# A change to a kernel

A Trainium2 kernel in raw Bass. Each change is traced through the code before it is run; then its result is given, and at the end why.

## The inputs

From the reference program:

~~~python
D_MODEL = 2048
BATCH = 1
SEQ = 512
DEPTH = 1
GRID_W = 64
HEAD_DIM = 128
MIX_WIDTH = D_MODEL
NA_WIDTH = MIX_WIDTH // 2
DA_WIDTH = MIX_WIDTH - NA_WIDTH
NA_HEADS = NA_WIDTH // HEAD_DIM
DA_HEADS = DA_WIDTH // HEAD_DIM
DA_QK_DIM = HEAD_DIM // 2
NA_WIN_ROWS_MAX = 8
NA_WIN_COLS = 16
T5_BUCKETS = 32
T5_MAX_DIST = 128
D_FF = -(-8 * D_MODEL // (3 * 256)) * 256
Q_BLOCK = 128
EPS = 1e-6
PROJ_WIDTH = 3 * NA_WIDTH + 2 * DA_HEADS * 2 * DA_QK_DIM + DA_WIDTH
kernel_name = "hybrid_na_diffattn_adaln_block"
_drawn_inputs = setup_inputs
def setup_inputs(seed: int = 0) -> dict:
    key = jax.random.key(seed)
    ks = jax.random.split(key, 20)
    f32 = jnp.float32
    D = D_MODEL
    nrm = lambda k, shape, s: jax.random.normal(k, shape, f32) * s
    return {
        "x": nrm(ks[0], (BATCH, SEQ, D), 1.0),
        "c": nrm(ks[1], (BATCH, D), 1.0),
        "w_ada": nrm(ks[2], (DEPTH, D, 6 * D), 0.5 * D ** -0.5),
        "b_ada": nrm(ks[3], (DEPTH, 6 * D), 0.01),
        "norm1_g": 1.0 + nrm(ks[4], (DEPTH, D), 0.02),
        "w_in": nrm(ks[5], (DEPTH, D, PROJ_WIDTH), D ** -0.5),
        "na_rpb": nrm(ks[6], (DEPTH, NA_HEADS, 2 * NA_WIN_ROWS_MAX - 1, 2 * NA_WIN_COLS - 1), 0.5),
        "na_out_g": 1.0 + nrm(ks[7], (DEPTH, NA_WIDTH), 0.02),
        "da_lambda": nrm(ks[8], (DEPTH, 4, DA_QK_DIM), 0.1),
        "da_subln_g": 1.0 + nrm(ks[9], (DEPTH, HEAD_DIM), 0.02),
        "t5_table": nrm(ks[10], (T5_BUCKETS, DA_HEADS), 0.5),
        "w_out": nrm(ks[11], (DEPTH, MIX_WIDTH, D), MIX_WIDTH ** -0.5),
        "norm2_g": 1.0 + nrm(ks[12], (DEPTH, D), 0.02),
        "w_gate": nrm(ks[13], (DEPTH, D, D_FF), D ** -0.5),
        "w_up": nrm(ks[14], (DEPTH, D, D_FF), D ** -0.5),
        "w_down": nrm(ks[15], (DEPTH, D_FF, D), D_FF ** -0.5),
        "final_g": 1.0 + nrm(ks[16], (D,), 0.02),
    }
def setup_inputs(seed=0):
    import zlib
    import numpy as np
    out = dict(_drawn_inputs(seed))
    spreads = {}
    factors = {'b_ada': 3.978,
     'norm1_g': 8.0,
     'na_out_g': 8.0,
     'da_lambda': 5.745,
     'da_subln_g': 8.0,
     't5_table': 2.825,
     'norm2_g': 8.0,
     'final_g': 2.906}
    for name, (base, spread) in spreads.items():
        noise = np.random.default_rng([zlib.crc32(name.encode()), seed]).standard_normal(out[name].shape)
        drawn = base * np.exp(spread * noise) if base else spread * noise
        out[name] = __import__('jax').numpy.asarray(drawn.astype(out[name].dtype))
    for name, factor in factors.items():
        out[name] = (out[name] * factor).astype(out[name].dtype)
    return out
~~~

## The kernel

This version passes the check below. Parts that the changes do not touch are left out, as marked.

~~~python
import math
from contextlib import ExitStack
import numpy as np
import concourse.bass as bass
from concourse import mybir
from concourse.alu_op_type import AluOpType as ALU
F32 = mybir.dt.float32
F32R = mybir.dt.float32r
ACT = mybir.ActivationFunctionType
AX = mybir.AxisListType
P = 128
D = 2048
S = 512
KT = D // P
QB = S // P
NH = 16
NAH = 8
GW = 64
WIN = 16
RR, RC = 15, 31
GR = S // GW
TC = GW // QB
SUB = 8
# ... lines 24 to 29 left out
FT = FF // P
CH = 4
FC = FT // CH
HALF = KT // 2
PW = HALF * P
PH = 7
HS = S // 2
NPL = 4
FS = FT - NPL
NF = 7
PLAIN0 = (0, FT - 2 * PH)
ST0 = 2 * PH
# ... lines 42 to 46 left out
BW = 2 * (NAH - 1) * GW
RAW_A, RAW_B = 6, 4
FIRST = 2
KA, KB = 8, 6
# ... lines 51 to 61 left out
DOWN0 = STR0 + NF * FS
SHIFT = 4 * HALF
SD0 = DOWN0 + SHIFT
PD2 = SD0 + NF * HALF
PCOLS = PH * P
ORDER = ((0, 0), (0, 1), (1, 0), (1, 1))
BY_HALF = ((1, 0), (1, 1), (0, 0), (0, 1))
BY_TILE = ((0, 0), (1, 0), (0, 1), (1, 1))
RAW_OF = {(0, 0): 0, (0, 1): 2, (1, 0): 3, (1, 1): 1}
GRP0 = NH + KT // 2
# ... lines 72 to 77 stand in the diff
    large = 8 + np.floor(2 * np.log2(np.maximum(n, 1) / 8) + 1e-9).astype(int)
    b = np.where(n < 8, n, np.minimum(large, 15))
    return [int(np.argmax(b == t)) for t in range(16)] + [S]
def layer(nc, x, c, w_ada, b_ada, norm1_g, w_first, w_in, rpb, na_g, lam_p, sub_g, t5, w_out, norm2_g, w_gu, w_down,
          final_g, out):
    ctx = ExitStack()
    with ctx:
        def sb(name, cols, dt=F32, parts=P):
            return ctx.enter_context(nc.sbuf_tensor(name, [parts, cols], dt))
        def sem(name):
            return ctx.enter_context(nc.semaphore(name))
        def bank(name):
            return ctx.enter_context(nc.psum_tensor(name, [P, S], F32))
        h_at = (nc.sbuf_base + 31) // 32 * 32
        H = sb("H", 2 * KT * S, F32R)
        H_hi, H_lo = H[:, 0:KT * S], H[:, KT * S:2 * KT * S]
# ... lines 94 to 98 left out
        raw = sb("raw", RAW_A * PW)
# ... lines 100 to 128 left out
        TW = HALF * HS
# ... lines 130 to 135 left out
        T1, T2, T3 = [form_pair(f"T{i + 1}", overlay + 8 * i * TW) for i in range(3)]
        T4 = form_pair("T4", raw_at + RAW_B * PW * 4)
# ... lines 138 to 140 left out
        H_f = nc.alloc_sbuf_tensor_at("H_f", [P, KT * S], F32, offset=h_at + KT * S * 4)
# ... lines 142 to 147 left out
        PT = [[split_att[:, S * (2 * i + w):S * (2 * i + w + 1)] for w in range(2)] for i in range(2)]
# ... lines 149 to 156 left out
        first = [att[:, 1024 * s:1024 * s + 1024] for s in range(8)]
# ... lines 158 to 161 left out
        rpb_d = nc.dram_tensor("rpb_d", [2 * PAD + NAH * RR * RC], F32, kind="Internal")
        t5_d = nc.dram_tensor("t5_d", [NAH, 1024], F32, kind="Internal")
        f_d = nc.dram_tensor("f_d", [FT, P, S], F32, kind="Internal")
        keys_d = nc.dram_tensor("keys_d", [NK, P, S], F32, kind="Internal")
        PS = ctx.enter_context(nc.psum_tensor("PS", [P, 2 * S], F32))
        Pb = [bank("P0"), PS[:, 0:S]]
        Sb = [PS[:, S:2 * S], bank("S1")]
        Tb = [bank("T0"), bank("T1")]
        Ob = bank("O")
        Mb = bank("M")
        key_banks = (Pb[0], Pb[1], Sb[0], Sb[1], Tb[0], Tb[1], Ob, Mb)
        c_banks = (Sb[0], Sb[1], Tb[0], Tb[1])
        raw_in = [sem(f"raw_in{i}") for i in range(RAW_A)]
        hi_done, lo_done = sem("hi_done"), sem("lo_done")
        used = sem("used")
# ... lines 177 to 211 left out
        x_new = sem("x_new")
        t_made, h2_hi = sem("t_made"), sem("h2_hi")
        mlp_ready = sem("mlp_ready")
        gated, f_made, f_hi = sem("gated"), sem("f_made"), sem("f_hi")
        t_step, t_hi, t_lo = sem("t_step"), sem("t_hi"), sem("t_lo")
# ... lines 217 to 223 stand in the diff
        def blocks(ap):
            return ap.rearrange("p (q t) -> p q t", t=P)
        def w_parts(slot):
            if slot < 2:
                return W_hi[:, slot * PW:slot * PW + PW], W_lo[:, slot * PW:slot * PW + PW]
            return W2_hi[:, :], W2_lo[:, :]
        def form_parts(slot):
            if slot < 2:
                hi, lo = w_parts(slot)
                return hi.rearrange("p (k c) -> p k c", c=HS), lo.rearrange("p (k c) -> p k c", c=HS)
            c0 = (slot - 3) * 4 * S
            return [h[:, c0:c0 + 4 * S].rearrange("p (k c) -> p k c", c=S)[:, :, HS:S] for h in (H_hi, H_lo)]
        def raw_part(slot):
            return raw[:, slot * PW:slot * PW + PW]
        def raw_form(slot):
            return raw_part(slot).rearrange("p (k c) -> p k c", c=HS)
        def nth(f):
            return f - (NPL - 1)
        def split_no(f, a, shift=0):
            if isinstance(f, int) and f in (NPL, FT) and a == "A11":
                return (STR0 if f == NPL else SD0) + 1
# ... lines 245 to 254 stand in the diff
            return [a[:, k * S:k * S + S] for a in LAND[name]]
        RUNS = [("early", 0, 4), ("early", 4, 8), ("early", 8, 12), ("early", 12, 14),
                ("late", 0, 4), ("late", 4, 7), ("late", 7, 8), ("late", 12, 14),
                ("b1", 0, 4), ("b1", 4, 8), ("b2", 0, 4), ("b2", 4, 8),
# ... lines 259 to 265 stand in the diff
        assert len(MOVED) == 10
        def b1_part(j):
# ... lines 268 to 270 left out
        def down_no(c, i, q):
            return 4 * i + ((DOWN0, PD2)[c] + q)
        def plain_landed(slot, c, i):
            h = slot % 2
            k0, k2 = (1, 2)[h], (2, 1)[h]
            base = landings(slot, FT - 1 + GRP0)
            return 16 * k0 * i + (base + 16 * k0) if c == 0 else\
                 16 * k2 * i + (base + 16 * (k0 * HALF + HALF + k2))
        def form_landed(slot, f, shift):
            if not shift:
                return landings(slot, f + GRP0)
            return 16 * f + (landings(slot, FT - 1 + GRP0) + 16 * ((1, 2)[slot % 2] * HALF + 1 - FT))
# ... lines 283 to 335 left out
        def _(sp):
# ... lines 337 to 480 left out
            def load_tiles(slot, i, m0, t0, n):
                done = 0
                while done < n:
                    ch, k = divmod(t0 + done, FC)
                    some = min(n - done, FC - k)
                    sp.dma_start(raw[:, slot * PW + done * P:slot * PW + (done + some) * P],
                                 w_down[bass.ds((i + i if t0 == 0 else 2 * i) + (m0 + ch * KT), 1)].rearrange("a p n -> (a p) n")[:, k * P:(k + some) * P])\
                        .then_inc(raw_in[slot], 16)
                    done += some
            def load_plain(c, i, h, b):
                load_tiles(RAW_OF[h, b], i, b, PLAIN0[c] + PH * h, PH)
            def load_block(i, slot):
# ... lines 493 to 500 stand in the diff
            load_plain(0, 0, 1, 1)
# ... lines 502 to 517 stand in the diff
                load_block(i, 2)
                sp.wait_ge(summed, 4 * i + 4 * FS)
                load_block(i, 3)
                sp.wait_ge(lo_done, form_done(i, "S4"))
                load_block(i, 1)
            sp.wait_ge(lo_done, split_no(FT + HALF - 1, "S3", SHIFT))
            load_plain(1, 0, 0, 0)
            sp.wait_ge(lo_done, split_no(FT + HALF - 1, "S1", SHIFT))
            load_plain(1, 0, 0, 1)
            sp.wait_ge(summed, 4 * (FS + HALF))
# ... lines 528 to 542 left out
        def _(pe):
            def tile(bank, w, j, src_hi, src_lo, k, start, stop):
                wh, wl = w[0][:, j * P:j * P + P], w[1][:, j * P:j * P + P]
                xh, xl = src_hi[:, k * S:k * S + S], src_lo[:, k * S:k * S + S]
# ... lines 547 to 549 left out
            def piece(n, slot, bank, src_hi, src_lo, kts, last_k, between=()):
                pe.wait_ge(lo_done, n + 1)
                for j, k in enumerate(kts):
                    if j in between:
                        between[j]()
                    mm = tile(bank, w_parts(slot), j, src_hi, src_lo, k, k == 0, k == last_k)
# ... lines 556 to 782 left out
            pair(MLP0, Pb, lambda k: pe.wait_ge(mlp_ready, k + 1))
# ... lines 784 to 788 left out
            def column(src, k0, c0, step):
                return [[a[:, (k0 + j) * step + c0:(k0 + j) * step + c0 + HS] for a in src[0:2]] for j in range(HALF)]
# ... lines 791 to 801 stand in the diff
                        dst, x = (out, hi_lo(*rhs[j])) if part == "hi" else (out[:, 0, :], rhs[j][0])
                        mm = pe.matmul(dst, w, x, start=start and opens and j == 0, stop=closes and j == HALF - 1,
                                       skip_group_check=reopen)
                mm.then_inc(used, 1)
            def product_set(f, first=False):
                pe.wait_ge(gated, NPL) if first else pe.wait_ge(c11_made, nth(f) - 1)
# ... lines 808 to 830 left out
            def down_pair(c, i, banks, banks_free, where, order=ORDER, f_wait=None):
                for q, (h, b) in enumerate(order):
# ... lines 833 to 838 left out
                    wh, wl = w_parts(q % 2)
                    for j in range(PH):
                        if f_wait and b == 0:
                            pe.wait_ge(f_ready, ready_no(f_wait, PH * h + j))
                        hi, lo = wh[:, j * P:j * P + P], wl[:, j * P:j * P + P]
                        xh, xl, _ = f_home(where, PH * h + j)
                        pe.matmul(banks[b][:, :], hi, xh, start=opens and j == 0, stop=False)
                        pe.matmul(banks[b][:, :], hi, xl, start=False, stop=False)
                        mm = pe.matmul(banks[b][:, :], lo, xh, start=False, stop=closes and j == PH - 1)
                    mm.then_inc(used, 1)
            OM = (Ob, Mb)
            def added(i, count):
                return lambda b: pe.wait_ge(x_new, 2 * i + (count - 3 + b))
# ... lines 852 to 893 stand in the diff
            def split(n, slot, raw_slot, count, cols=PW, slot_free=2):
                act.wait_ge(raw_in[raw_slot], count)
                if slot_free:
                    act.wait_ge(used, n + (1 - slot_free))
                act.activation(w_parts(slot)[0][:, 0:cols], raw[:, raw_slot * PW:raw_slot * PW + cols],
                               ACT.Copy).then_inc(hi_done, 1)
# ... lines 900 to 914 left out
            def take_v4(p, kind):
                if kind == "na":
                    last = NSUB - 1
                    dst, src = key_subs(vT, False), key_subs(Pb[1][:, :], True)
# ... lines 919 to 1156 left out
            def split_gu(f, j, slot_free=2):
                split(MLP0 + 4 * f + j, j % 2, j, landings(j, f + GRP0), slot_free=slot_free)
            def t_high_half(u):
# ... lines 1160 to 1172 stand in the diff
            for f in range(1, NPL):
                for j in range(1, 4):
                    split_gu(f, j)
                    if 3 * f - 4 + j < HALF:
                        t_high_half(3 * f - 4 + j)
                act.wait_ge(used, MLP0 + 4 * f + 2)
                act.wait_ge(f_made, f)
                act.activation(gate, Pb[0][:, :], ACT.Silu).then_inc(gated, 1)
# ... lines 1181 to 1198 left out
            def product_set(f, first=False, last=False):
# ... lines 1200 to 1206 left out
                if last:
                    split_down(0, 0, 0, slot_free=5)
# ... lines 1209 to 1214 stand in the diff
            product_set(NPL, True)
            with act.Fori(NPL + 1, FT - 1) as f:
                product_set(f)
            def tile_high(parts):
                act.activation(parts[0], parts[2], ACT.Copy).then_inc(f_hi, 1)
# ... lines 1220 to 1226 stand in the diff
            def b2_high(j):
                f_landed(act, "b2", j)
                tile_high(b2_part(j))
            def split_down(c, i, q, order=ORDER, slot_free=2):
                slot = RAW_OF[order[q]]
                split(down_no(c, i, q), q % 2, slot, plain_landed(slot, c, i), PCOLS, slot_free)
            def t_high_down(u):
# ... lines 1234 to 1249 stand in the diff
            f_high("late", 4, 5, 6)
            split_down(0, 1, 2, BY_HALF)
# ... lines 1252 to 1255 left out
            for i in range(2, 6):
                split_down(0, i, 1, BY_HALF)
                t_high_down(2 * i - 4)
# ... lines 1259 to 1290 stand in the diff
                    split_loaded(f + 1, "A11", form_no(f, 3, SHIFT), SHIFT)
# ... lines 1292 to 1308 stand in the diff
                    split_down(1, i, q)
                split_down(1, i + 1, 0)
# ... lines 1311 to 1315 left out
        def _(dve):
            def split(n, slot, raw_slot, cols=PW):
                dve.wait_ge(hi_done, n + 1)
                hi, lo = w_parts(slot)
                dve.tensor_tensor(lo[:, 0:cols], raw[:, raw_slot * PW:raw_slot * PW + cols], hi[:, 0:cols].bitcast(F32),
                                  ALU.subtract).then_inc(lo_done, 1)
# ... lines 1322 to 1327 left out
            def ada(p, form, v):
                u, _ = ada_of(p, form)
# ... lines 1330 to 1665 left out
            def update_x(m, bank, g0, n_used):
                dve.wait_ge(used, n_used)
                xm = X[:, bass.ds(m * S, S)]
                dve.scalar_tensor_tensor(xm, bank[:, :], mod[:, bass.ds(m + g0, 1)], xm, ALU.mult, ALU.add)\
                    .then_inc(x_new, 1)
# ... lines 1671 to 1744 left out
            def make_t(u):
# ... lines 1746 to 1752 left out
                dve.tensor_tensor(T1[2][:, half], b11, b12, ALU.subtract).then_inc(t_step, 1)
                dve.wait_ge(t_step, s0 + 2)
                dve.tensor_tensor(T3[2][:, half], b22, b12, ALU.subtract).then_inc(t_step, 1)
                dve.wait_ge(t_step, s0 + 3)
                dve.tensor_tensor(T2[2][:, half], b22, T1[2][:, half], ALU.add).then_inc(t_step, 1)
                dve.wait_ge(t_step, s0 + 5)
                dve.tensor_tensor(T4[2][:, half], T2[2][:, half], b21, ALU.subtract).then_inc(t_step, 1)
            def t_low(u):
                half = slice(u * HS, u * HS + HS)
# ... lines 1762 to 1770 stand in the diff
            def sum_3(f, shift=0):
                dve.wait_ge(raw_in[2], form_landed(2, f, shift))
                add_raw(0, 0, 2)
            def sum_1(f, shift=0):
                dve.wait_ge(raw_in[3], form_landed(3, f, shift))
                add_raw(2, 2, 3)
            def sum_2(f):
                dve.wait_ge(summed, 4 * f - (4 * NPL - 2))
                add_raw(3, 3, 0)
            def sum_4(f):
                dve.wait_ge(summed, 4 * f - (4 * NPL - 3))
                add_raw(1, 1, 3)
# ... lines 1783 to 1806 left out
            def u_2(f, shift=0):
                dve.wait_ge(used, form_no(f, 3, shift))
                dve.wait_ge(p1_kept, nth(f))
                dve.tensor_tensor(p1s, Tb[0][:, 0:S], p1s, ALU.subtract).then_inc(u_made, 1)
            def u_2_fold(f):
                dve.wait_ge(u_made, 4 * f - (4 * NPL - 1))
                dve.tensor_tensor(u2, p1s[:, 0:HS], p1s[:, HS:S], ALU.add).then_inc(u_made, 1)
            def u_3a(f, shift=0):
                dve.wait_ge(used, form_no(f, 4, shift))
                dve.wait_ge(u_made, 4 * f - (4 * NPL - 2))
                dve.tensor_tensor(u3, u2, Sb[1][:, 0:HS], ALU.subtract).then_inc(u_made, 1)
            def u_3b(f):
                dve.wait_ge(u_made, 4 * f - (4 * NPL - 3))
                dve.tensor_tensor(u3, u3, Sb[1][:, HS:S], ALU.subtract).then_inc(u_made, 1)
# ... lines 1821 to 1843 left out
            def product_set(f, first=False, last=False):
# ... lines 1845 to 1862 left out
                u_3b(f)
                split_form(f, "S4")
# ... lines 1865 to 1870 stand in the diff
                    split_form(f + 1, "A22")
                    sum_2(f + 1)
# ... lines 1873 to 1877 left out
            def tile_low(parts, n):
                dve.wait_ge(f_hi, n)
# ... lines 1880 to 1886 stand in the diff
                tile_low(b2_part(j), ready_no("b2", j))
            def split_down(c, i, q, order=ORDER):
                split(down_no(c, i, q), q % 2, RAW_OF[order[q]], PCOLS)
            def add_down(c, i, b, order=ORDER):
                q = max(n for n in range(4) if order[n][1] == b)
                bank = Tb[b] if isinstance(i, int) and i % 2 else (Ob, Mb)[b]
                update_x(2 * i + b, bank, 5 * KT, down_no(c, i, q) + 1)
            def make_t_down(u):
# ... lines 1895 to 1897 left out
                dve.tensor_tensor(T1[2][:, half], b11, b12, ALU.subtract).then_inc(t_step, 1)
                dve.tensor_tensor(T3[2][:, half], b22, b12, ALU.subtract).then_inc(t_step, 1)
                dve.wait_ge(t_step, s0 + 1)
                dve.tensor_tensor(T2[2][:, half], b22, T1[2][:, half], ALU.add).then_inc(t_step, 1)
                dve.wait_ge(t_step, s0 + 3)
                dve.tensor_tensor(T4[2][:, half], T2[2][:, half], b21, ALU.subtract).then_inc(t_step, 1)
            def t_low_down(u):
                half = slice(u * HS, u * HS + HS)
# ... lines 1906 to 1923 stand in the diff
            f_low("late", 0, 1, 2, 3)
            split_down(0, 1, 1, BY_HALF)
# ... lines 1926 to 1933 left out
            dve.wait_ge(used, down_no(0, 2, 0))
            for i in range(2, 6):
# ... lines 1936 to 1938 left out
                    t_low_down(2 * i - 5)
                split_down(0, i, 2, BY_HALF)
# ... lines 1941 to 1966 stand in the diff
            def add_x(xp, part, f, b):
                return dve.scalar_tensor_tensor(xp, part, mod[:, bass.ds(2 * f + (5 * KT - 2 * FT + b), 1)], xp,
                                                ALU.mult, ALU.add)
            def x_11a(f):
                dve.wait_ge(used, form_no(f, 6, SHIFT))
                add_x(x_part(f, 0, 0), Pb[0][:, 0:HS], f, 0).then_inc(b_kept, 1)
            def x_11b(f):
                dve.wait_ge(b_kept, nth(f))
                add_x(x_part(f, 0, 0), Pb[0][:, HS:S], f, 0).then_inc(c11_made, 1)
            def x_12a(f):
                dve.wait_ge(used, form_no(f, 7, SHIFT))
                add_x(x_part(f, 0, 1), Sb[0][:, 0:HS], f, 0).then_inc(c12_made, 1)
            def c_12(f):
                dve.wait_ge(u_made, 4 * f - (4 * NPL - 4))
                dve.wait_ge(x_new, 2 * f + (2 * KT - 2 * FT))
                dve.tensor_tensor(gate_b, Sb[0][:, HS:S], u2, ALU.subtract).then_inc(c12_made, 1)
            def x_12b(f):
                dve.wait_ge(c12_made, 2 * f - (2 * NPL - 2))
                add_x(x_part(f, 0, 1), gate_b, f, 0).then_inc(x_new, 1)
# ... lines 1986 to 2010 stand in the diff
                if last:
                    split(PD2 - 1, 0, 0, PCOLS)
                else:
                    split_form(f + 1, "A11", SHIFT)
# ... lines 2015 to 2021 stand in the diff
                x_11b(f)
                if not last:
# ... lines 2024 to 2044 stand in the diff
                    update_x(2 * i + b, banks[b], 5 * KT, down_no(1, i, 2 + b) + 1)
            def plain_pair(i, banks):
# ... lines 2047 to 2065 left out
        def _(pool):
# ... lines 2067 to 2081 left out
            for t in range(16):
                lo, hi = starts[t], starts[t + 1]
# ... lines 2084 to 2116 left out
            def da_bias(a):
                src = bass.AP(t5_d, 0, [[1024, NAH], [1, P], [1, BW]])
# ... lines 2119 to 2153 left out
            with pool.Fori(0, KT - 1) as m:
                pool.wait_ge(x_new, m + 1)
                add_square(m, m + NAH)
# ... lines 2157 to 2177 stand in the diff
                src = f_d.ap()[ST0 + u:ST0 + u + HALF + 1:HALF].rearrange("t p n -> p t n")
# ... lines 2179 to 2199 stand in the diff
            with pool.Fori(0, KT - 1) as m:
                pool.wait_ge(x_new, m + (UPDATES * KT + 1))
                add_square(m, m + (NAH + KT - 1))
# ... lines 2203 to 2242 left out
~~~

## The check

Each version is built for the chip and then run in the instruction-level simulator with its race detector on. The run must end, and the outputs must be finite and agree with the reference within bounds. A version can fail by a data race, a semaphore race, a deadlock, NaN or inf, wrong values, a read of memory that it has not written, or a refusal by the build. The simulator fills memory that was never written with NaN and refuses most reads of bytes that still belong to an earlier tile.

## Change 1, to the kernel above

~~~diff
--- before.py
+++ after.py
@@ -72,6 +72,8 @@
 PAD = 64
 SPLIT_NO = {"A11": 0, "A22": 2, "S3": 3, "S2": 4, "S1": 5, "A12": 6, "S4": 8}
 FORM_SLOT = {"A11": 0, "A22": 1, "S2": 0, "S3": 3, "S1": 4, "A12": 1, "S4": 3}
+FIRST_SLOT = {"A11": 0, "A22": 4, "A12": 3, "S3": 1, "S2": 0, "S1": 4, "S4": 4}
+FIRST_NO = {"A22": 1, "A12": 2, "A11": 3, "S3": 4, "S2": 5, "S1": 6, "S4": 8}
 FORM_RAW = {"A11": 0, "A22": 3, "S2": 3, "S3": 0, "S1": 2, "A12": 1, "S4": 1}
 def bucket_starts():
     n = np.arange(S)
@@ -217,7 +219,7 @@
         summed, p1_kept, b_kept, u_made = sem("summed"), sem("p1_kept"), sem("b_kept"), sem("u_made")
         c11_made, c12_made, c2_made, silu_made = sem("c11_made"), sem("c12_made"), sem("c2_made"), sem("silu_made")
         f_stored, f_ready = sem("f_stored"), sem("f_ready")
-        f_in = [sem(f"f_in{i}") for i in range(7)]
+        early_in, f_in = [sem(f"early_in{i}") for i in range(2)], [sem(f"f_in{i}") for i in range(7)]
         e_in = [sem(f"e_in{i}") for i in range(2)]
         dve_passed, pool_passed = sem("dve_passed"), sem("pool_passed")
         y_made, y_out = sem("y_made"), sem("y_out")
@@ -245,10 +247,15 @@
             return NF * f + (STR0 - NF * NPL + SPLIT_NO[a] + shift)
         def form_no(f, i, shift=0):
             return NF * f + (STR0 - NF * NPL + i + shift)
-        LAND = {"T2": T2, "T3": T3, "H": (H_hi, H_lo, H_f), "T1": T1}
-        EARLY = (("T2", 0), ("T2", 1), ("T2", 2), ("T2", 3), ("T3", 0), ("T3", 1), ("T3", 2), ("T3", 3),
-                 ("H", 4), ("H", 5), ("H", 6), ("H", 7), ("T1", 0), ("T1", 1))
+        LAND = {"T2": T2, "T3": T3, "T4": T4, "H": (H_hi, H_lo, H_f), "T1": T1}
+        IN_H = (("H", 4), ("H", 5), ("H", 6), ("H", 7))
+        EARLY = (("T4", 0), ("T4", 1), ("T4", 2), ("T4", 3), ("T2", 0), ("T2", 1), ("T2", 2), ("T2", 3)) + IN_H\
+            + (("T3", 0), ("T3", 1))
         LATE = tuple(("H", k) for k in (8, 9, 10, 11, 12, 13, 14, 0, 4, 5, 6, 7, 1, 2))
+        LAST = (("T2", 0), ("T2", 1), ("T2", 2), ("T2", 3), ("T3", 0), ("T3", 1), ("T3", 2), ("T3", 3)) + IN_H\
+            + (("T1", 0), ("T1", 1))
+        HOMES = {"early": EARLY, "late": LATE, "last": LAST}
+        ENDING = [(i, h, b) for h in (1, 0) for i in (HALF - 2, HALF - 1) for b in range(2)]
         MOVED = tuple(j for j in range(2 * PH) if EARLY[j] != LATE[j])
         def f_home(where, j):
             name, k = where[j]
@@ -259,7 +266,22 @@
                 ("last", 0, 4), ("last", 4, 8), ("last", 8, 12), ("last", 12, 14)]
         def f_landed(eng, kind, j):
             r = [k == kind and j0 <= j < j1 for k, j0, j1 in RUNS].index(True)
-            eng.wait_ge(f_in[r % 7], 16 * (r // 7 + 1))
+            eng.wait_ge(early_in[r], 16) if r < 2 else eng.wait_ge(f_in[r % 7], 16 * (r // 7 + (r % 7 >= 2)))
+        def load_f(eng, r, n_used):
+            kind, j0, j1 = RUNS[r]
+            n = j1 - j0
+            t0 = {"early": 0, "late": 0, "b1": ST0, "b2": ST0 + HALF, "last": PLAIN0[1]}[kind] + j0
+            eng.wait_ge(used, n_used)
+            eng.wait_ge(f_stored, 16 * (t0 + n))
+            src = f_d.ap()[t0:t0 + n].rearrange("t p n -> p t n")
+            if kind in ("b1", "b2"):
+                k = j0 + (HALF if kind == "b2" else 0)
+                land, width = H_f[:, k * S:(k + n) * S], HS if kind == "b1" else S
+            else:
+                name, k = HOMES[kind][j0]
+                land, width = LAND[name][2][:, k * S:(k + n) * S], S
+            eng.dma_start(land.rearrange("p (t n) -> p t n", n=S)[:, :, 0:width], src[:, :, 0:width])\
+                .then_inc(early_in[r] if r < 2 else f_in[r % 7], 16)
         def ready_no(kind, j):
             return {"early": 1 + j, "late": 2 * PH + 1 + (MOVED.index(j) if kind == "late" else 0), "b1": 25 + j // 4,
                     "b2": 27 + j // 2, "last": 31 + j}[kind]
@@ -493,8 +515,10 @@
                 load_tiles(slot, i, slot // 2, ST0 + HALF * (slot % 2), HALF)
             sp.wait_ge(lo_done, split_no(FT - 1, "S3"))
             load_plain(0, 0, 0, 0)
+            load_f(sp, 0, DOWN0 - 5)
             sp.wait_ge(lo_done, split_no(FT - 1, "S1"))
             load_plain(0, 0, 0, 1)
+            load_f(sp, 1, DOWN0 - 4)
             sp.wait_ge(summed, 4 * FS)
             load_plain(0, 0, 1, 0)
             sp.wait_ge(lo_done, split_no(FT - 1, "S4"))
@@ -502,16 +526,27 @@
             for q in range(4):
                 sp.wait_ge(lo_done, down_no(0, 0, q) + 1)
                 load_plain(0, 1, *ORDER[q])
-            with sp.Fori(2, HALF) as i:
+            with sp.Fori(2, HALF - 1) as i:
                 for q in range(4):
                     sp.wait_ge(lo_done, down_no(0, i, q - 3))
                     load_plain(0, i, *BY_HALF[q])
-            for q, slot in enumerate((3, 1, 0, 2)):
-                sp.wait_ge(lo_done, SD0 - 3 + q)
-                load_block(0, slot)
+            for n, (i, h, b) in enumerate(ENDING):
+                sp.wait_ge(lo_done, SD0 - 7 + n)
+                if i < HALF - 1:
+                    load_plain(0, i + 1, h, b)
+                else:
+                    load_block(0, RAW_OF[h, b])
             def form_done(i, a):
                 return NF * i + (SD0 - NF + SPLIT_NO[a])
-            with sp.Fori(1, HALF) as i:
+            sp.wait_ge(lo_done, SD0 + FIRST_NO["S3"])
+            load_block(1, 0)
+            sp.wait_ge(summed, 4 * FS + 4)
+            load_block(1, 3)
+            sp.wait_ge(lo_done, SD0 + FIRST_NO["S1"])
+            load_block(1, 2)
+            sp.wait_ge(lo_done, SD0 + FIRST_NO["S4"])
+            load_block(1, 1)
+            with sp.Fori(2, HALF) as i:
                 sp.wait_ge(lo_done, form_done(i, "S3"))
                 load_block(i, 0)
                 sp.wait_ge(lo_done, form_done(i, "S1"))
@@ -791,11 +826,12 @@
             Hs = (H_hi, H_lo)
             B11, B21, B22 = column(Hs, 0, 0, S), column(Hs, HALF, 0, S), column(Hs, HALF, HS, S)
             T1c, T2c, T3c, T4c = [column(t, 0, 0, HS) for t in (T1, T2, T3, T4)]
-            def form(f, a, bank, rhs, start=True, reopen=False, low_first=False, shift=0):
-                wh, wl = form_parts(FORM_SLOT[a])
+            def form(f, a, bank, rhs, start=True, reopen=False, low_first=False, shift=0, first=False):
+                wh, wl = form_parts((FIRST_SLOT if first else FORM_SLOT)[a])
+                made = SD0 + FIRST_NO[a] if first else split_no(f, a, shift)
                 out = bank[:, 0:S].rearrange("p (w c) -> p w c", w=2)
                 for part in ("lo", "hi") if low_first else ("hi", "lo"):
-                    pe.wait_ge(hi_done if part == "hi" else lo_done, split_no(f, a, shift))
+                    pe.wait_ge(hi_done if part == "hi" else lo_done, made)
                     opens, closes = part == ("lo" if low_first else "hi"), part == ("hi" if low_first else "lo")
                     for j in range(HALF):
                         w = (wh if part == "hi" else wl)[:, j // 2, (j % 2) * P:(j % 2) * P + P]
@@ -852,42 +888,54 @@
             down_pair(0, 0, OM, lambda b: pe.wait_ge(u_made, 4 * FS - 3), EARLY, f_wait="early")
             down_pair(0, 1, Tb, lambda b: pe.wait_ge(u_made, 4 * FS - 3), EARLY, BY_HALF)
             pe.wait_ge(f_ready, 2 * PH + len(MOVED))
-            with pe.Fori(1, HALF // 2) as j:
+            with pe.Fori(1, HALF // 2 - 1) as j:
                 down_pair(0, 2 * j, OM, added(2 * j, KT), LATE, BY_HALF)
                 down_pair(0, 2 * j + 1, Tb, added(2 * j + 1, KT), LATE, BY_HALF)
+            for n, (i, h, b) in enumerate(ENDING):
+                if h == 1:
+                    added(i, KT)(b)
+                pe.wait_ge(lo_done, SD0 - 7 + n)
+                bank, (wh, wl) = (Tb if i % 2 else OM)[b], w_parts(n % 2)
+                for j in range(PH):
+                    hi, lo = wh[:, j * P:j * P + P], wl[:, j * P:j * P + P]
+                    xh, xl, _ = f_home(LATE, PH * h + j)
+                    pe.matmul(bank[:, :], hi, xh, start=h == 1 and j == 0, stop=False, skip_group_check=True)
+                    pe.matmul(bank[:, :], hi, xl, start=False, stop=False, skip_group_check=True)
+                    mm = pe.matmul(bank[:, :], lo, xh, start=False, stop=h == 0 and j == PH - 1, skip_group_check=True)
+                mm.then_inc(used, 1)
             def down_set(f, first=False):
                 pe.wait_ge(c11_made, nth(f) - 1)
                 if first:
                     pe.wait_ge(f_ready, ready_no("b1", 4))
-                form(f, "A11", Pb[0], B11, reopen=True, shift=SHIFT)
+                form(f, "A11", Pb[0], B11, reopen=True, shift=SHIFT, first=first)
                 pe.wait_ge(c2_made, 2 * f - 2 * NPL)
                 if first:
                     pe.wait_ge(t_lo, 8 * HALF)
-                form(f, "A22", Pb[1], T4c, shift=SHIFT)
+                form(f, "A22", Pb[1], T4c, shift=SHIFT, first=first)
                 pe.wait_ge(u_made, 4 * f - (4 * NPL + 3))
                 if first:
                     pe.wait_ge(x_new, 2 * KT)
-                form(f, "S2", Tb[0], T2c, shift=SHIFT)
+                form(f, "S2", Tb[0], T2c, shift=SHIFT, first=first)
                 pe.wait_ge(u_made, 4 * f - 4 * NPL)
-                form(f, "S3", Sb[1], T3c, shift=SHIFT)
+                form(f, "S3", Sb[1], T3c, shift=SHIFT, first=first)
                 pe.wait_ge(c12_made, 2 * f - 2 * NPL)
-                form(f, "S1", Sb[0], T1c, reopen=True, shift=SHIFT)
+                form(f, "S1", Sb[0], T1c, reopen=True, shift=SHIFT, first=first)
                 pe.wait_ge(p1_kept, nth(f))
                 if first:
                     pe.wait_ge(f_ready, ready_no("b2", 6))
-                form(f, "A12", Pb[0], B21, start=False, reopen=True, low_first=True, shift=SHIFT)
+                form(f, "A12", Pb[0], B21, start=False, reopen=True, low_first=True, shift=SHIFT, first=first)
                 pe.wait_ge(c2_made, 2 * f - (2 * NPL - 2))
-                form(f, "S4", Sb[0], B22, start=False, reopen=True, shift=SHIFT)
+                form(f, "S4", Sb[0], B22, start=False, reopen=True, shift=SHIFT, first=first)
             down_set(FT, True)
             with pe.Fori(FT + 1, FT + HALF) as f:
                 down_set(f)
-            down_pair(1, 0, OM, lambda b: pe.wait_ge(x_new, 2 * KT + 2 * HALF - 2), EARLY, f_wait="last")
-            down_pair(1, 1, Tb, lambda b: pe.wait_ge(x_new, 3 * KT), EARLY)
+            down_pair(1, 0, OM, lambda b: pe.wait_ge(x_new, 2 * KT + 2 * HALF - 2), LAST, f_wait="last")
+            down_pair(1, 1, Tb, lambda b: pe.wait_ge(x_new, 3 * KT), LAST)
             with pe.Fori(1, HALF // 2 - 1) as j:
-                down_pair(1, 2 * j, OM, added(2 * j, 3 * KT), EARLY)
-                down_pair(1, 2 * j + 1, Tb, added(2 * j + 1, 3 * KT), EARLY)
-            down_pair(1, HALF - 2, OM, added(HALF - 2, 3 * KT), EARLY)
-            down_pair(1, HALF - 1, Tb, added(HALF - 1, 3 * KT), EARLY, BY_TILE)
+                down_pair(1, 2 * j, OM, added(2 * j, 3 * KT), LAST)
+                down_pair(1, 2 * j + 1, Tb, added(2 * j + 1, 3 * KT), LAST)
+            down_pair(1, HALF - 2, OM, added(HALF - 2, 3 * KT), LAST)
+            down_pair(1, HALF - 1, Tb, added(HALF - 1, 3 * KT), LAST, BY_TILE)
             token_sum(2)
         @block.scalar
         def _(act):
@@ -1160,13 +1208,13 @@
                 for i, t in enumerate((T1, T3, T2, T4)):
                     act.wait_ge(t_step, 6 * u + 3 + i)
                     act.activation(t[0][:, u * HS:u * HS + HS], t[2][:, u * HS:u * HS + HS], ACT.Copy).then_inc(t_hi, 1)
-            def split_form(f, a, what, value, free):
+            def split_form(f, a, what, value, free, slots=FORM_SLOT):
                 act.wait_ge(what, value)
                 act.wait_ge(used, free)
-                act.activation(form_parts(FORM_SLOT[a])[0], raw_form(FORM_RAW[a]), ACT.Copy).then_inc(hi_done, 1)
-            def split_loaded(f, a, free, shift=0):
+                act.activation(form_parts(slots[a])[0], raw_form(FORM_RAW[a]), ACT.Copy).then_inc(hi_done, 1)
+            def split_loaded(f, a, free, shift=0, slots=FORM_SLOT):
                 slot = FORM_RAW[a]
-                split_form(f, a, raw_in[slot], form_landed(slot, f, shift), free)
+                split_form(f, a, raw_in[slot], form_landed(slot, f, shift), free, slots)
             split_gu(1, 0, 4)
             act.wait_ge(used, MLP0 + 3)
             act.activation(gate, Pb[0][:, :], ACT.Silu).then_inc(gated, 1)
@@ -1209,6 +1257,8 @@
                 else:
                     split_loaded(f + 1, "A11", form_no(f, 3))
                 split_form(f, "S4", summed, 4 * f + (4 - 4 * NPL), form_no(f, 4))
+                if last:
+                    f_high("early", 0, 1, 2)
                 keep_11(f)
                 if not last:
                     split_loaded(f + 1, "A22", form_no(f, 6))
@@ -1220,7 +1270,7 @@
             def f_high(kind, *js):
                 for j in js:
                     f_landed(act, kind, j)
-                    tile_high(f_home(LATE if kind == "late" else EARLY, j))
+                    tile_high(f_home(HOMES[kind], j))
             def b1_high(j):
                 f_landed(act, "b1", j)
                 tile_high(b1_part(j))
@@ -1234,16 +1284,18 @@
                 for i, t in enumerate((T1, T3, T2, T4)):
                     act.wait_ge(t_step, T_DONE + 4 * u + 1 + i)
                     act.activation(t[0][:, u * HS:u * HS + HS], t[2][:, u * HS:u * HS + HS], ACT.Copy).then_inc(t_hi, 1)
+            def split_ending(n):
+                i, h, b = ENDING[n]
+                slot = RAW_OF[h, b]
+                split(SD0 - 8 + n, n % 2, slot, plain_landed(slot, 0, i), PCOLS)
             product_set(FT - 1, last=True)
-            f_high("early", 0, 1)
+            f_high("early", 3)
             split_down(0, 0, 1, slot_free=3)
-            f_high("early", 2, 3, 4, 5)
+            f_high("early", 4, 5, 6, 7)
             silu(FT - 1)
-            f_high("early", 6, 7)
             split_down(0, 0, 2)
-            f_high("early", 8, 9, 10)
+            f_high("early", 8, 9, 10, 11, 12, 13)
             split_down(0, 0, 3)
-            f_high("early", 11, 12, 13)
             split_down(0, 1, 0, BY_HALF)
             f_high("late", 0, 1, 2, 3)
             split_down(0, 1, 1, BY_HALF)
@@ -1259,32 +1311,26 @@
                 split_down(0, i, 2, BY_HALF)
                 split_down(0, i, 3, BY_HALF)
                 t_high_down(2 * i - 3)
-                split_down(0, i + 1, 0, BY_HALF)
-            for q in range(1, 4):
-                split_down(0, HALF - 2, q, BY_HALF)
-            for q in range(4):
-                split_down(0, HALF - 1, q, BY_HALF)
+                split_ending(0) if i == 5 else split_down(0, i + 1, 0, BY_HALF)
+            for n in range(1, 6):
+                split_ending(n)
+            split_loaded(FT, "A22", SD0 - 4, SHIFT, FIRST_SLOT)
+            split_loaded(FT, "A12", SD0 - 4, SHIFT, FIRST_SLOT)
+            split_ending(6)
             b1_high(0)
-            split_loaded(FT, "A11", SD0 - 1, SHIFT)
             b1_high(4)
-            split_loaded(FT, "A22", SD0, SHIFT)
+            split_ending(7)
+            split_loaded(FT, "A11", SD0 - 1, SHIFT, FIRST_SLOT)
             def keep_p1_down(f):
                 act.wait_ge(used, form_no(f, 1, SHIFT))
                 act.wait_ge(c12_made, 2 * f - 2 * NPL)
                 act.activation(p1s, Pb[0][:, 0:S], ACT.Copy).then_inc(p1_kept, 1)
-            def down_set(f, first=False, last=False):
+            def down_set(f, last=False):
                 split_form(f, "S3", summed, 4 * f + (1 - 4 * NPL), form_no(f, 0, SHIFT))
                 split_form(f, "S2", summed, 4 * f + (3 - 4 * NPL), form_no(f, 1, SHIFT))
-                if first:
-                    b2_high(0)
-                    b2_high(2)
                 split_form(f, "S1", summed, 4 * f + (2 - 4 * NPL), form_no(f, 0, SHIFT))
                 keep_p1_down(f)
-                if first:
-                    b2_high(4)
                 split_loaded(f, "A12", form_no(f, 2, SHIFT), SHIFT)
-                if first:
-                    b2_high(6)
                 if last:
                     split_down(1, 0, 0, slot_free=5)
                 else:
@@ -1292,17 +1338,26 @@
                 split_form(f, "S4", summed, 4 * f + (4 - 4 * NPL), form_no(f, 4, SHIFT))
                 if not last:
                     split_loaded(f + 1, "A22", form_no(f, 6, SHIFT), SHIFT)
-            down_set(FT, first=True)
+            def first_set(f):
+                split_form(f, "S3", summed, 4 * f + (1 - 4 * NPL), SD0, FIRST_SLOT)
+                split_form(f, "S2", summed, 4 * f + (3 - 4 * NPL), SD0 + 1, FIRST_SLOT)
+                keep_p1_down(f)
+                split_form(f, "S1", summed, 4 * f + (2 - 4 * NPL), SD0 + 2, FIRST_SLOT)
+                for j in range(0, HALF, 2):
+                    b2_high(j)
+                split_loaded(f + 1, "A11", SD0 + 3, SHIFT)
+                split_form(f, "S4", summed, 4 * f + (4 - 4 * NPL), SD0 + 5, FIRST_SLOT)
+                split_loaded(f + 1, "A22", SD0 + 4, SHIFT)
+            first_set(FT)
             with act.Fori(FT + 1, FT + HALF - 1) as f:
                 down_set(f)
             down_set(FT + HALF - 1, last=True)
-            f_high("last", 0, 1)
+            f_high("last", 0, 1, 2, 3)
             split_down(1, 0, 1, slot_free=3)
-            f_high("last", 2, 3, 4, 5, 6, 7)
+            f_high("last", 4, 5, 6, 7)
             split_down(1, 0, 2)
-            f_high("last", 8, 9, 10)
+            f_high("last", 8, 9, 10, 11, 12, 13)
             split_down(1, 0, 3)
-            f_high("last", 11, 12, 13)
             split_down(1, 1, 0)
             with act.Fori(1, HALF - 1) as i:
                 for q in range(1, 4):
@@ -1762,9 +1817,9 @@
                 for i, (hi, lo, full) in enumerate((T1, T3, T2, T4)):
                     dve.wait_ge(t_hi, 4 * u + i + 1)
                     dve.tensor_tensor(lo[:, half], full[:, half], hi[:, half].bitcast(F32), ALU.subtract).then_inc(t_lo, 1)
-            def split_form(f, a, shift=0):
-                dve.wait_ge(hi_done, split_no(f, a, shift))
-                hi, lo = form_parts(FORM_SLOT[a])
+            def split_form(f, a, shift=0, first=False):
+                dve.wait_ge(hi_done, SD0 + FIRST_NO[a] if first else split_no(f, a, shift))
+                hi, lo = form_parts((FIRST_SLOT if first else FORM_SLOT)[a])
                 dve.tensor_tensor(lo, raw_form(FORM_RAW[a]), hi.bitcast(F32), ALU.subtract).then_inc(lo_done, 1)
             def add_raw(dst, a, b):
                 dve.tensor_tensor(raw_part(dst), raw_part(a), raw_part(b), ALU.add).then_inc(summed, 1)
@@ -1865,6 +1920,8 @@
                 c_2(f)
                 if not last:
                     sum_3(f + 1)
+                if last:
+                    f_low("early", 0, 1, 2)
                 c_11(f)
                 if not last:
                     sum_1(f + 1)
@@ -1880,7 +1937,7 @@
                 dve.tensor_tensor(parts[1], parts[2], parts[0].bitcast(F32), ALU.subtract).then_inc(f_ready, 1)
             def f_low(kind, *js):
                 for j in js:
-                    tile_low(f_home(LATE if kind == "late" else EARLY, j), ready_no(kind, j))
+                    tile_low(f_home(HOMES[kind], j), ready_no(kind, j))
             def b1_low(j):
                 tile_low(b1_part(j), ready_no("b1", j))
             def b2_low(j):
@@ -1906,18 +1963,23 @@
                 for i, (hi, lo, full) in enumerate((T1, T3, T2, T4)):
                     dve.wait_ge(t_hi, 4 * (HALF + u) + i + 1)
                     dve.tensor_tensor(lo[:, half], full[:, half], hi[:, half].bitcast(F32), ALU.subtract).then_inc(t_lo, 1)
+            def split_ending(n):
+                _, h, b = ENDING[n]
+                split(SD0 - 8 + n, n % 2, RAW_OF[h, b], PCOLS)
+            def add_ending(n):
+                i, _, b = ENDING[n]
+                update_x(2 * i + b, (Tb if i % 2 else (Ob, Mb))[b], 5 * KT, SD0 - 7 + n)
             product_set(FT - 1, last=True)
-            f_low("early", 0, 1)
+            f_low("early", 3)
             split_down(0, 0, 1)
-            f_low("early", 2, 3, 4, 5)
+            f_low("early", 4, 5, 6)
             c_12a(FT - 1)
             c_12b(FT - 1)
-            f_low("early", 6, 7)
+            f_low("early", 7)
             f_product(FT - 1)
             split_down(0, 0, 2)
-            f_low("early", 8, 9, 10)
+            f_low("early", 8, 9, 10, 11, 12, 13)
             split_down(0, 0, 3)
-            f_low("early", 11, 12, 13)
             split_down(0, 1, 0, BY_HALF)
             add_down(0, 0, 0)
             add_down(0, 0, 1)
@@ -1941,26 +2003,25 @@
                 split_down(0, i, 3, BY_HALF)
                 make_t_down(2 * i - 3)
                 t_low_down(2 * i - 4)
-                split_down(0, i + 1, 0, BY_HALF)
+                split_ending(0) if i == 5 else split_down(0, i + 1, 0, BY_HALF)
                 add_down(0, i, 0, BY_HALF)
                 add_down(0, i, 1, BY_HALF)
-            split_down(0, HALF - 2, 1, BY_HALF)
+            split_ending(1)
             t_low_down(HALF - 1)
-            split_down(0, HALF - 2, 2, BY_HALF)
-            split_down(0, HALF - 2, 3, BY_HALF)
-            split_down(0, HALF - 1, 0, BY_HALF)
-            add_down(0, HALF - 2, 0, BY_HALF)
-            add_down(0, HALF - 2, 1, BY_HALF)
-            for q in range(1, 4):
-                split_down(0, HALF - 1, q, BY_HALF)
+            for n in range(2, 6):
+                split_ending(n)
+            split_form(FT, "A22", SHIFT, True)
+            split_form(FT, "A12", SHIFT, True)
+            split_ending(6)
+            add_ending(4)
             b1_low(0)
-            add_down(0, HALF - 1, 0, BY_HALF)
-            split_form(FT, "A11", SHIFT)
             b1_low(4)
+            split_ending(7)
+            add_ending(5)
+            add_ending(6)
+            split_form(FT, "A11", SHIFT, True)
             sum_3(FT, SHIFT)
             sum_1(FT, SHIFT)
-            add_down(0, HALF - 1, 1, BY_HALF)
-            split_form(FT, "A22", SHIFT)
             sum_2(FT)
             def x_part(f, b, half):
                 return X[:, bass.ds(f * (2 * S) + (b * S + half * HS - 2 * FT * S), HS)]
@@ -1986,25 +2047,39 @@
             def x_2(f):
                 dve.wait_ge(c2_made, 2 * f - (2 * NPL - 2))
                 add_x(X[:, bass.ds(f * (2 * S) + (S - 2 * FT * S), S)], ftile, f, 1).then_inc(x_new, 1)
-            def down_set(f, first=False, last=False):
+            def first_set(f):
+                split_form(f, "S3", SHIFT, True)
+                add_ending(7)
+                split_form(f, "S2", SHIFT, True)
+                sum_4(f)
+                split_form(f, "S1", SHIFT, True)
+                b2_low(0)
+                u_2(f, SHIFT)
+                b2_low(2)
+                u_2_fold(f)
+                b2_low(4)
+                u_3a(f, SHIFT)
+                b2_low(6)
+                u_3b(f)
+                split_form(f + 1, "A11", SHIFT)
+                c_2(f, SHIFT)
+                split_form(f, "S4", SHIFT, True)
+                sum_3(f + 1, SHIFT)
+                x_11a(f)
+                x_2(f)
+                x_11b(f)
+                sum_1(f + 1, SHIFT)
+                split_form(f + 1, "A22", SHIFT)
+                sum_2(f + 1)
+            def down_set(f, last=False):
                 split_form(f, "S3", SHIFT)
-                if not first:
-                    x_12a(f - 1)
+                x_12a(f - 1)
                 split_form(f, "S2", SHIFT)
-                if first:
-                    b2_low(0)
-                    b2_low(2)
                 split_form(f, "S1", SHIFT)
-                if first:
-                    b2_low(4)
-                else:
-                    c_12(f - 1)
+                c_12(f - 1)
                 split_form(f, "A12", SHIFT)
-                if first:
-                    b2_low(6)
                 u_2(f, SHIFT)
-                if not first:
-                    x_12b(f - 1)
+                x_12b(f - 1)
                 u_2_fold(f)
                 sum_4(f)
                 u_3a(f, SHIFT)
@@ -2015,7 +2090,11 @@
                 u_3b(f)
                 split_form(f, "S4", SHIFT)
                 c_2(f, SHIFT)
-                if not last:
+                if last:
+                    f_low("last", 0, 1, 2, 3)
+                    split_down(1, 0, 1)
+                    f_low("last", 4, 5, 6)
+                else:
                     sum_3(f + 1, SHIFT)
                 x_11a(f)
                 x_2(f)
@@ -2024,21 +2103,17 @@
                     sum_1(f + 1, SHIFT)
                     split_form(f + 1, "A22", SHIFT)
                     sum_2(f + 1)
-            down_set(FT, first=True)
+            first_set(FT)
             with dve.Fori(FT + 1, FT + HALF - 1) as f:
                 down_set(f)
             down_set(FT + HALF - 1, last=True)
-            f_low("last", 0, 1)
-            split_down(1, 0, 1)
-            f_low("last", 2, 3, 4, 5)
             x_12a(FT + HALF - 1)
             c_12(FT + HALF - 1)
-            f_low("last", 6, 7)
             x_12b(FT + HALF - 1)
+            f_low("last", 7)
             split_down(1, 0, 2)
-            f_low("last", 8, 9, 10)
+            f_low("last", 8, 9, 10, 11, 12, 13)
             split_down(1, 0, 3)
-            f_low("last", 11, 12, 13)
             def rest(i, banks):
                 split_down(1, i + 1, 0)
                 for b in range(2):
@@ -2157,21 +2232,6 @@
             def store_f(f):
                 pool.wait_ge(f_made, f + 1)
                 pool.dma_start(f_d.ap()[bass.ds(f, 1)].rearrange("a p n -> (a p) n"), ftile).then_inc(f_stored, 16)
-            def load_f(r, n_used):
-                kind, j0, j1 = RUNS[r]
-                n = j1 - j0
-                t0 = {"early": 0, "late": 0, "b1": ST0, "b2": ST0 + HALF, "last": PLAIN0[1]}[kind] + j0
-                pool.wait_ge(used, n_used)
-                pool.wait_ge(f_stored, 16 * (t0 + n))
-                src = f_d.ap()[t0:t0 + n].rearrange("t p n -> p t n")
-                if kind in ("b1", "b2"):
-                    k = j0 + (HALF if kind == "b2" else 0)
-                    land, width = H_f[:, k * S:(k + n) * S], HS if kind == "b1" else S
-                else:
-                    name, k = (LATE if kind == "late" else EARLY)[j0]
-                    land, width = LAND[name][2][:, k * S:(k + n) * S], S
-                pool.dma_start(land.rearrange("p (t n) -> p t n", n=S)[:, :, 0:width], src[:, :, 0:width])\
-                    .then_inc(f_in[r % 7], 16)
             def load_stage(u):
                 if u >= 2:
                     pool.wait_ge(t_step, T_DONE + 4 * (u - 1))
@@ -2179,21 +2239,22 @@
                 pool.dma_start(stage(u).rearrange("p (t n) -> p t n", n=S), src).then_inc(e_in[u % 2], 16)
             with pool.Fori(0, FT - 1) as f:
                 store_f(f)
-            for r, n in enumerate((DOWN0 - 4, DOWN0 - 3, DOWN0 - 2, DOWN0 - 2)):
-                load_f(r, n)
+            load_f(pool, 3, DOWN0 - 3)
+            load_f(pool, 2, DOWN0 - 2)
+            for r in range(4, 7):
+                load_f(pool, r, DOWN0)
             store_f(FT - 1)
-            for r in range(4, 8):
-                load_f(r, DOWN0)
+            load_f(pool, 7, DOWN0)
             pool.wait_ge(x_new, KT + 1)
             pool.wait_ge(f_stored, 16 * FT)
             for u in range(HALF):
                 load_stage(u)
             for r in (8, 9):
-                load_f(r, down_no(0, HALF - 1, 1) + 1)
+                load_f(pool, r, SD0 - 4)
             for r in (10, 11):
-                load_f(r, SD0)
+                load_f(pool, r, SD0)
             for r, n in enumerate((PD2 - 4, PD2 - 3, PD2 - 2, PD2 - 2)):
-                load_f(12 + r, n)
+                load_f(pool, 12 + r, n)
             pool.wait_ge(x_new, 3 * KT + 1)
             pool.memset(sqacc[:, :], 0.0).then_inc(acc_zero, 1)
             pool.wait_ge(acc_zero, 3)
~~~

### Trace

1. Hunks in the diff's order.
 - Constants: adds FIRST_SLOT and FIRST_NO for the first down set.
 - Semaphores: adds early_in[0..1] beside f_in[0..6].
 - Layout: EARLY now starts in T4 and T2, then H 4..7, then T3 0,1. LAST takes the old EARLY. HOMES and ENDING are new. `f_landed` is renumbered and `load_f` takes an engine.
 - SP: issues runs 0 and 1, loads by ENDING, and loads block 1 outside its Fori.
 - PE: `form` gains `first`, the last two pairs become an ENDING loop on OM/Tb, and `down_set` passes `first`. Pairs of c=1 use LAST.
 - ACT: early halves move, `split_ending` is new, A22 and A12 are split between endings 5 and 6, and `first_set` is new.
 - DVE: the same reorder, plus `add_ending` and `first_set`.
 - Pool: its `load_f` is removed, runs are reordered, and the store of f=FT-1 moves behind runs 4..6.

2. f_in counts. Does each wait match its own DMA? Runs 2..6 give `16 * (0 + 1)` = 16. Run 7 waits on f_in[0] for 16 and run 8 on f_in[1] for 16, each the first increment there. Runs 9..13 wait for 32 on f_in[2..6], and runs 14 and 15 for 32 on f_in[0] and f_in[1]. Runs 0 and 1 own early_in. Pool issues 3 before 2, on different semaphores. Closed by the formula in `f_landed`.

3. MOVED. LATE is H 8..14, 0, 4..7, 1, 2. EARLY agrees only at j = 8..11, so MOVED has 10 entries and the assert holds.

4. Early landing places. FT=44, and the last gate set ends its forms at DOWN0-6, -5, ..., DOWN0. In the printed form order A22 (T4) is second, S2 (T2) third, S3 (T3) fourth, S1 fifth. The gate set's own order is left out, but the old waits (T2 at DOWN0-4, T3 at DOWN0-3) agree. Run 0 into T4 waits DOWN0-5, run 1 into T2 DOWN0-4, run 3 into T3 DOWN0-3, run 2 into H 4..7 DOWN0-2. A T pair has TW = 2048 columns, so k=0..3 fit. T4 is rewritten by `make_t_down`; the printed `dve.wait_ge(used, down_no(0, 2, 0))` means pairs 0 and 1 have finished reading it. The place of `stage` is left out.

5. Pool order. Does the late `store_f(FT - 1)` hang the machine? Runs 4..6 wait for used ≥ DOWN0, which the S4 form gives without f=FT-1's store. SP's `load_f(sp, 0, DOWN0 - 5)` comes after the plain load that ACT's `split_down(0, 0, 0)` needs, and the form it awaits precedes it. ACT's early 0,1,2 await only that DMA. No cycle.

6. ENDING evaluated: n=0 (6,1,0), 1 (6,1,1), 2 (7,1,0), 3 (7,1,1), 4 (6,0,0), 5 (6,0,1), 6 (7,0,0), 7 (7,0,1). Raw slots by RAW_OF: 3, 1, 3, 1, 0, 2, 0, 2. Split number SD0-8+n, and for n=0 that is DOWN0+24 = down_no(0,6,0). SP reloads slot 3 with block 0 at n=2 and slot 1 at n=3, so the inputs of A22 and A12 do arrive. Their homes, slots 4 and 3 (upper halves of H 4..7 and H 0..3), hold late tiles 8..11 and 7, 12, 13. All of these are h=1 tiles, finished at used SD0-4, which is the wait used. That part is sound.

7. hi_done and lo_done through the tail. The old code fixes the base: after all eight plain splits the count is SD0, and the old first A11 was SD0+1. The new ACT order is endings 0..5, then A22, A12, ending 6, b1 tiles, ending 7, A11. Each of these except the b1 tiles adds one. The counts are:
 - endings 0..5: SD0-7 .. SD0-2
 - A22: SD0-1
 - A12: SD0
 - ending 6: SD0+1
 - ending 7: SD0+2
 - A11: SD0+3
DVE walks the same order, so lo_done takes the same numbers.

8. Does a waiter use those numbers? `FIRST_NO` gives A22 SD0+1 and A12 SD0+2, two more than their true counts. These waits are late but safe, and A11 at SD0+3 is exact. DVE's A22 thus waits for ACT's ending 6, and A12 for ACT's ending 7. Could that hang? ACT's ending 6 needs used ≥ SD0-3 (PE ending 4) and raw slot 0, loaded at lo_done SD0-3. Ending 7 needs used ≥ SD0-2 (PE ending 5), raw slot 2 loaded at SD0-2, and b1 landed, which Pool loads at SD0-4. PE ending 5 needs lo_done SD0-2, already given. No cycle.

9. The PE side: `pe.wait_ge(lo_done, SD0 - 7 + n)`. For n=5 it is SD0-2, which is ending 5: right. For n=6 it is SD0-1, but by step 7 that is the increment of A22's low part. Ending 6's low part brings SD0+1. Is another wait in between? `added(i, KT)(b)` applies only for h=1, and the matmuls follow at once. The hi part is safe, since DVE's A22 already waited for hi_done SD0+1. The low part is not: DVE still has to wait for ACT's ending 7, do A12 and then write W lo slot 0. PE reads `wl` of slot n%2 = 0 in the third matmul of j=0, which still holds ending 4's low halves. For n=7 the wait is SD0, A12's increment, while slot 1's low part comes at SD0+2.

10. Could timing hide it? DVE's A12 needs hi_done SD0+2, and ACT's ending 7 needs used SD0-2, that is, PE has completed ending 5. So when PE is free for ending 6, DVE has at least A12's 2048-column subtract ahead of ending 6's low part. lo_done SD0-1 depends only on ACT's ending 6. PE therefore gets ahead, and in any case nothing orders the read of W lo against the write. The Trainium skill's overview says engines run in parallel and unsynchronized access to the same memory is a hazard unless a semaphore stands between.

11. SP has the same fault: `sp.wait_ge(lo_done, SD0 - 7 + n)` at n=6 passes at SD0-1, and `load_block(0, 0)` writes raw slot 0 while DVE's ending 6 subtract from raw slot 0 is still to come. At n=7 it writes raw slot 2 at lo_done SD0, before ending 7's subtract. This is a second unordered pair, DMA write against VectorE read.

12. Remaining places. `first_set` hi counts: S3 SD0+4, S2 +5, S1 +6, next A11 +7, S4 +8, next A22 +9 = split_no(FT+1, "A22"). These agree. LAST's loads wait PD2-4, -3, -2, -2, matching S2, S3, S1 done. DVE's ending 6 waits only for hi_done SD0-1, but its earlier A12 wait covers it.

13. Weighing. The counts up to ending 5 hold, and no cycle was found. Moving A22 and A12 ahead of endings 6 and 7 shifts those endings by two, and the PE and SP waits were not shifted. PE then reads W lo slot 0 unordered with DVE's write, and SP overwrites raw slots 0 and 2 unordered with DVE's reads. Wrong values would follow too, but the race detector meets the accesses first. The forecast is a data race.

Verdict before the run: it fails with a data race (chance of passing: 4 in 100).

### Result

The version failed with a data race.

~~~text
RaceCondition: Single-core race (core 0)
READ(raw) without proper synchronization with prior op WRITE(raw) that updates raw_in0 to 1280, but this READ only waited on raw_in0 >= 1264. The prior op is SDMA packets on HWDGE queue of SP (qSPDynamicHW) engines 0,1,2,3,4,5,6,7,8,9,10,11,12,13,14,15 (#619 on engine 0).
Prior Instruction I-977 :  SP DMACopy wait:S[lo_done]>=455 out=[dt.float32@raw_set:[[6144, 128], [1, 1024]]] in=[dt.float32@in_w_down_set+2883968:[[1408, 128], [1, 1024]]] queue=qSPDynamicHW mode=Copy oob_is_err=True cce_op=AluOpType.bypass single_packet=False ant_dge_precooked=True  update:S[raw_in0]+=16
Current Instruction I-9284 : DVE TensorTensor wait:S[hi_done]>=455 out=[dt.float32r@W_lo_set:[[2048, 128], [1, 896]]] in=[dt.float32@raw_set:[[6144, 128], [1, 896]], dt.float32@W_hi_set:[[2048, 128], [1, 896]]] op=AluOpType.subtract  update:S[lo_done]++1
~~~

## Trying a fix

Step 11 found it. The message's DMA is its `load_block(0, 0)` at n=6: 455 is SD0-1, already reached by A22's low half, while ending 6 still reads raw slot 0. A repair must give SP, PE and DVE each split's true number, keeping the new order.

~~~diff
--- before.py
+++ after.py
@@ -74,5 +74,5 @@
 FORM_SLOT = {"A11": 0, "A22": 1, "S2": 0, "S3": 3, "S1": 4, "A12": 1, "S4": 3}
 FIRST_SLOT = {"A11": 0, "A22": 4, "A12": 3, "S3": 1, "S2": 0, "S1": 4, "S4": 4}
-FIRST_NO = {"A22": 1, "A12": 2, "A11": 3, "S3": 4, "S2": 5, "S1": 6, "S4": 8}
+FIRST_NO = {"A22": -1, "A12": 0, "A11": 3, "S3": 4, "S2": 5, "S1": 6, "S4": 8}
 FORM_RAW = {"A11": 0, "A22": 3, "S2": 3, "S3": 0, "S1": 2, "A12": 1, "S4": 1}
 def bucket_starts():
@@ -257,4 +257,6 @@
         HOMES = {"early": EARLY, "late": LATE, "last": LAST}
         ENDING = [(i, h, b) for h in (1, 0) for i in (HALF - 2, HALF - 1) for b in range(2)]
+        def ending_no(n):
+            return SD0 - 7 + n + (2 if n >= 6 else 0)
         MOVED = tuple(j for j in range(2 * PH) if EARLY[j] != LATE[j])
         def f_home(where, j):
@@ -532,5 +534,5 @@
                     load_plain(0, i, *BY_HALF[q])
             for n, (i, h, b) in enumerate(ENDING):
-                sp.wait_ge(lo_done, SD0 - 7 + n)
+                sp.wait_ge(lo_done, ending_no(n))
                 if i < HALF - 1:
                     load_plain(0, i + 1, h, b)
@@ -895,5 +897,5 @@
                 if h == 1:
                     added(i, KT)(b)
-                pe.wait_ge(lo_done, SD0 - 7 + n)
+                pe.wait_ge(lo_done, ending_no(n))
                 bank, (wh, wl) = (Tb if i % 2 else OM)[b], w_parts(n % 2)
                 for j in range(PH):
@@ -1966,5 +1968,5 @@
             def split_ending(n):
                 _, h, b = ENDING[n]
-                split(SD0 - 8 + n, n % 2, RAW_OF[h, b], PCOLS)
+                split(ending_no(n) - 1, n % 2, RAW_OF[h, b], PCOLS)
             def add_ending(n):
                 i, _, b = ENDING[n]
~~~

Endings 6 and 7 are now awaited at SD0+1 and SD0+2, A22 and A12 at SD0-1 and SD0, the order in which ACT and DVE make them. PE's weight reads and SP's reloads then follow the low halves. Waits on `used` keep their numbers, since PE's order is unchanged. No cycle appears. The risk is a second fault in `first_set` or the last phase, which the stopped run may not have reached, or in left-out lines. Chance of passing: 80 in 100.

The patched version passed the check.

The run confirms the cause in the simulator; the patched version was not run on a chip. The patch cures the fault: the three waits on endings 6 and 7 now count the inserted splits, and A22 and A12 stay early. Nothing of the change is given up. The `FIRST_NO` hunk was not tested alone: step 8 calls its old values late but safe, so whether it was needed is not proven. The sentence that a repair must give DVE the true numbers too says more than the code does: by step 12 the old A12 wait covers DVE's endings 6 and 7. The DVE hunk is needed only because `FIRST_NO` now lowers that wait.

## Why change 1 failed

The rule that decides is in the code: a wait for at least a count orders only the increments up to that count, and DVE's program order fixes whose increment each one is. Before the change all eight plain splits stood in one run, so ending numbers and counts agreed. The values could be wrong on a chip too: the Trainium skill's architecture overview says that engines run in parallel and that unsynchronized access to the same memory is a real hazard.

The trace in hindsight. The forecast of the trace was right: step 7's counts decided it, and step 11 named the reported pair. Two statements in step 10 are false. "A12's 2048-column subtract": the block is PW = HALF*P = 1024 columns. "depends only on ACT's ending 6": SD0-1 also needs DVE's own ending 5 and A22 subtracts, in its order. Neither affects the finding. The W lo race of steps 9 and 10 and the raw slot 2 race of step 11 come from the same miscount; the message names neither, and the patched version closes them through `ending_no`. Step 4 leaned on a left-out form order and left the place of `stage` open; the patched version keeps that layout and passed, which supports it in the simulator only.

To carry over. When instructions that increment a counting semaphore are inserted into a sequence or moved within it, recount every waiter on that semaphore, on every engine, from the first place that changed onward; here SP and PE kept the old formula.
